# A change to a kernel

A Trainium2 kernel in Tile. Each change is traced through the code before it is run; then its result is given, and at the end why.

## The inputs

From the reference program:

~~~python
D_MODEL = 1024
BATCH = 1
SEQ = 1024
DEPTH = 2
GRID_W = 64
CTX_LEN = 256
W_A = 256
H_A = 4
DH_A = 64
HGRN_CHUNK = 16
W_B = 384
H_B = 4
DH_B = 96
MLSTM_CHUNK = 64
W_C = 384
H_C = 6
DH_C = 64
WIN_ROWS = 8
WIN_COLS = 16
W_MIX = W_A + W_B + W_C
ROPE_BASE = 10000.0
EPS = 1e-6
SPLITS = (('a_q', W_A), ('a_ff', W_A), ('a_fb', W_A), ('a_i', W_A), ('a_z', W_A),
          ('b_q', W_B), ('b_k', W_B), ('b_v', W_B), ('b_o', W_B), ('b_z', W_B), ('b_g', 4 * H_B),
          ('c_q', W_C), ('c_k', W_C), ('c_v', W_C), ('c_z', W_C))
P_IN = 5 * W_A + 5 * W_B + 4 * H_B + 4 * W_C
kernel_name = 'hybrid_hgrn2_mlstm_natten_block'
_drawn_inputs = setup_inputs
def setup_inputs(seed: int = 0) -> dict:
    key = jax.random.key(seed)
    ks = jax.random.split(key, 16)
    nrm = jax.random.normal
    f32 = jnp.float32
    gate_b = jnp.concatenate([0.1 * nrm(ks[12], (DEPTH, 2, H_B), f32),
                              3.0 + 0.5 * nrm(ks[13], (DEPTH, 2, H_B), f32)], axis=1)
    return {
        'x': nrm(ks[0], (BATCH, SEQ, D_MODEL), f32),
        'c': nrm(ks[1], (BATCH, D_MODEL), f32),
        'ctx': nrm(ks[2], (BATCH, CTX_LEN, D_MODEL), f32),
        'c_ctx': nrm(ks[3], (D_MODEL,), f32),
        'w_mod': 0.5 * D_MODEL ** -0.5 * nrm(ks[4], (DEPTH, D_MODEL, 3 * D_MODEL), f32),
        'b_mod': 0.02 * nrm(ks[5], (DEPTH, 3 * D_MODEL), f32),
        'g_pre': 1.0 + 0.02 * nrm(ks[6], (DEPTH, D_MODEL), f32),
        'g_post': 1.0 + 0.02 * nrm(ks[7], (DEPTH, D_MODEL), f32),
        'w_in': D_MODEL ** -0.5 * nrm(ks[8], (DEPTH, D_MODEL, P_IN), f32),
        'w_out': W_MIX ** -0.5 * nrm(ks[9], (DEPTH, W_MIX, D_MODEL), f32),
        'hgrn_lb': 0.5 * nrm(ks[10], (DEPTH, 2, W_A), f32),
        'hgrn_gn': 1.0 + 0.02 * nrm(ks[11], (DEPTH, W_A), f32),
        'mlstm_gate_b': gate_b,
        'mlstm_gn': 1.0 + 0.02 * nrm(ks[14], (DEPTH, W_B), f32),
        'na_rpb': 0.02 * nrm(ks[15], (DEPTH, H_C, 2 * WIN_ROWS - 1, 2 * WIN_COLS - 1), f32),
    }
def setup_inputs(seed=0):
    import zlib
    import numpy as np
    out = dict(_drawn_inputs(seed))
    spreads = {}
    factors = {'g_pre': 3.484,
     'g_post': 6.747,
     'hgrn_lb': 4.275,
     'hgrn_gn': 8.0,
     'mlstm_gn': 8.0,
     'na_rpb': 8.0}
    for name, (base, spread) in spreads.items():
        noise = np.random.default_rng([zlib.crc32(name.encode()), seed]).standard_normal(out[name].shape)
        drawn = base * np.exp(spread * noise) if base else spread * noise
        out[name] = __import__('jax').numpy.asarray(drawn.astype(out[name].dtype))
    for name, factor in factors.items():
        out[name] = (out[name] * factor).astype(out[name].dtype)
    return out
~~~

## The kernel

This version passes the check below. Parts that the changes do not touch are left out, as marked.

~~~python
import math
from itertools import zip_longest
from contextlib import ExitStack, nullcontext
import numpy as np
import concourse.bass as bass
import concourse.tile as tile
from concourse import mybir
F32 = mybir.dt.float32
F32R = mybir.dt.float32r
U8 = mybir.dt.uint8
BF16 = mybir.dt.bfloat16
AF = mybir.ActivationFunctionType
ALU = mybir.AluOpType
PSUM = bass.MemoryType.PSUM
DRAM = bass.MemoryType.DRAM
P = 128
D = 1024
KD = 8
T = 1024
TC = 256
TA = T + TC
PR = 4000
NT = TA // P
NCX = TC // P
LA = 64
NCH = TA // LA
# ... lines 27 to 30 left out
HB, DB = 4, 96
HA, DA = 4, 64
HC, DC = 6, 64
LEVELS = (1, 2, 4, 8, 16, 32)
KC0 = (0, 8, 24, 40)
KCW = (24, 32, 32, 24)
NWIN = 12 * 32
WW = 608
MT = 36
ORDER = ("p0 p1 v q0 p2 f0 f1 p3 q1 f2 f3 G0 G1 e0 G2 c0 d0 G3 e1 G4 c1 d1 e2 G5 c2 d2 G6 G7 W",) * 2
ORDER = ORDER[0] + "".join(f" o{t}" for t in range(10)), ORDER[1] + "".join(f" o{t}" for t in range(2, 10))
PC0 = 50
HG = [sum(1 << 3 * k + g for g in range(3) for k in range(8) if c[g] >> k & 1) for c in ((0, 127, 85), (0, 255, 85))]
PB = 2
S0 = 3
# ... lines 46 to 52 stand in the diff
    with ctx:
        _build(ctx, tc, nc, I, out, dbg, upto)
def _build(ctx, tc, nc, I, out, dbg, upto):
    pool = lambda name, bufs, **k: ctx.enter_context(tc.tile_pool(name=name, bufs=bufs, **k))
    cst = pool("cst", 1)
    sm = pool("sm", 2)
    wp = pool("wp", 7)
    hxp = pool("hxp", 1)
    wk = pool("wk", 1)
    pp = pool("pp", 2, space=PSUM)
    pb = pool("pb", 2, space=PSUM)
    pm = pool("pm", 2, space=PSUM)
    dr = pool("dr", 1, space=DRAM)
    V, A, G, PE = nc.vector, nc.scalar, nc.gpsimd, nc.tensor
    def wt(i, shape, name, dtype=F32):
        return wk.tile(shape, dtype, tag=f"s{i}", name=name)
    def wpt(tag, name, dtype=F32):
        return wp.tile([P, WW], dtype, tag=tag, name=name, bufs={"wh": 7, "wl": 6, "wr": 2}[tag])
    def tqt(name, n=512):
        return sm.tile([P, n], F32, tag="tq", name=name, bufs=3)
    def ahead(n):
        return tc.high_priority(offset=n) if n else nullcontext()
    x1d = dr.tile([TA, D], F32, name="x1d")
    yTd = [dr.tile([D, TA], F32, name=f"yTd{l}") for l in range(2)]
    gTd = [dr.tile([D, TA], F32, name=f"gTd{l}") for l in range(2)]
    ggd = [dr.tile([KD, 2, P], F32, name=f"ggd{l}") for l in range(2)]
    qsd = [dr.tile([2 * P, TA], F32, name=f"qsd{l}") for l in range(2)]
    fsd = [dr.tile([2, HA, P, TA], F32, name=f"fsd{l}") for l in range(2)]
    vsd = [dr.tile([2, P, NT, P], F32, name=f"vsd{l}") for l in range(2)]
    rwd = [dr.tile([8, TA], F32, name=f"rwd{l}") for l in range(2)]
# ... lines 83 to 89 left out
    def load_x(l, t):
        x = wt(XS[l][t], [P, D], f"xi{l}_{t}")
# ... lines 92 to 97 left out
    ones = cst.tile([P, LA], F32, name="ones")
# ... lines 99 to 104 left out
    A.activation(cth, cc, AF.Tanh, scale=0.5)
    V.scalar_tensor_tensor(cc, cth, 1.0, cc, op0=ALU.add, op1=ALU.mult)
    V.tensor_scalar(cc, cc, 0.5, None, op0=ALU.mult)
# ... lines 108 to 115 left out
    lmask = cst.tile([P, len(LEVELS), LA], U8, name="lmask")
# ... lines 117 to 123 left out
    V.memset(lk[:, 0], -math.log(2.0))
# ... lines 125 to 127 left out
    A.activation(sp, sp, AF.Ln, bias=1.0)
    V.scalar_tensor_tensor(sp, dd, 0.0, sp, op0=ALU.min, op1=ALU.subtract)
    V.tensor_tensor(dd, sp, dd, op=ALU.subtract)
    V.tensor_scalar(lk[:, 1], dd, -math.log(2.0), None, op0=ALU.add)
# ... lines 132 to 134 left out
    def constants():
        nc.sync.dma_start(rot0, I["rot0"])
        nc.sync.dma_start(rot1, I["rot1"])
        t = tqt("lmaskf")[:, 0:len(LEVELS) * LA].rearrange("p (l t) -> p l t", t=LA)
# ... lines 139 to 146 left out
    for l in range(2):
        mv.append(cst.tile([P, 2, KD, 2], F32, name=f"mv{l}"))
        gm.append(cst.tile([P, KD, 2], F32, name=f"gm{l}"))
# ... lines 150 to 152 left out
        A.activation(dst, src, AF.Identity, bias=bmod[:, l, j:j + 1], scale=gpp[:, l, s - 1, k:k + 1] if s else 1.0)
    def gate_row(l):
        ps = pm.tile([P, 512], F32, tag="pm", name=f"gmps{l}")
        PE.transpose(ps[0:2 * KD, 0:P], gm[l].rearrange("p k w -> p (k w)"), ident)
        gr = sm.tile([2 * KD, P], F32, tag="On", name=f"gr{l}", bufs=1)
        V.tensor_copy(gr, ps[0:2 * KD, 0:P])
        nc.sync.dma_start(ggd[l].rearrange("k w c -> (k w) c"), gr)
    def silu_row(dst, th):
        A.activation(th, dst, AF.Tanh, scale=0.5)
        V.scalar_tensor_tensor(dst, th, 1.0, dst, op0=ALU.add, op1=ALU.mult)
        V.tensor_scalar(dst, dst, 0.5, None, op0=ALU.mult)
    def dots(dst, w, rows, junk):
        for i, r in enumerate(rows):
# ... lines 166 to 172 left out
            rows = sm.tile([P, 2, RQ], F32, tag="tg", name=f"crows{i0}", bufs=1)
# ... lines 174 to 191 left out
    pace = [0.0, math.inf]
    def spare(n):
        for _ in range(n):
# ... lines 195 to 202 left out
    def norm(l, t, x):
        if l == 0:
            junk = pb.tile([P, D], F32, tag="pb", name=f"xj{l}_{t}") if t < 6 else wt(10, [P, D], f"xj{l}_{t}")
# ... lines 206 to 208 left out
    class Hx:
        def __init__(self, l, xns):
            self.l, self.xns, self.parts = l, xns, {}
        def tiles(self, k):
            if k not in self.parts:
                self.parts[k] = [hxp.tile([P, TA], F32R, tag=f"h{c}{k}", name=f"h{c}{self.l}_{k}") for c in "hl"]
# ... lines 215 to 217 left out
        def transposes(self, k, t0, n, ps=None):
            if ps is None:
                nm = f"hxps{self.l}_{t0}_{k}"
                ps = pb.tile([P, D], F32, tag="pb", name=nm) if n > 4 or k % 2 else pm.tile([P, 512], F32, tag="pm", name=nm)
# ... lines 222 to 224 left out
        def spread(self, k, t0, n, ps=None):
# ... lines 226 to 230 left out
            sc, sh = mv[l][:, 1, k, w:w + 1], mv[l][:, 0, k, w:w + 1]
            for c0 in range(0, n * P, 512):
                N = min(512, n * P - c0)
                s = slice(t0 * P + c0, t0 * P + c0 + N)
                nm = f"hf{l}_{t0}_{c0}_{k}"
                if t0 == 0:
                    fu = tqt(nm)
                elif k % 2:
                    fu = wk.tile([P, 5, P], F32, tag=f"h{k // 2 % 2}", name=nm).rearrange("p a b -> p (a b)")
                else:
                    fu = sm.tile([P, NWIN + TC], F32, tag="RB", name=nm)
                A.activation(fu[:, :N], ps[:, c0:c0 + N], AF.Identity, scale=sc, bias=sh)
                V.tensor_copy(hh[:, s], fu[:, :N])
                (G if HG[l] >> k * 3 + TG.index((t0, n)) & 1 else V).tensor_tensor(hl[:, s], fu[:, :N], hh[:, s].bitcast(F32), op=ALU.subtract)
        def spreads(self, k):
            nm = f"hxps{self.l}_0_{k}"
            if k % 2:
                ps = pb.tile([P, D], F32, tag="pb", name=nm)
                pss = [ps[:, 0:512], ps[:, 512:D]]
            else:
                pss = [pm.tile([P, 512], F32, tag="pm", name=f"{nm}_{i}") for i in range(2)]
            for g, ps in zip(TG, pss):
                self.transposes(k, *g, ps)
            for g, ps in zip(TG, pss):
                self.spread(k, *g, ps)
    ev = [EV]
    clk = [0.0]
    def mm(out, lhsT, rhs, start=True, stop=True):
        n = math.prod(rhs.shape[1:])
# ... lines 260 to 267 left out
    def split(raw, wh, wl, eng=None):
        A.activation(wh, raw, AF.Copy)
        (eng or G).tensor_tensor(wl, raw, wh.bitcast(F32), op=ALU.subtract)
    pre = {}
    def load_w(slab, per, n, name, first=False):
        ws = []
        for i in range(KD // per):
            wl = wpt("wl", f"wl{name}_{i}", F32R)
            wh = wpt("wh", f"wh{name}_{i}", F32R)
            raw = (sm.tile([P, NWIN + TC], F32, tag="RB", name=f"wr{name}_{i}") if first and i > 1
                   else wpt("wr", f"wr{name}_{i}"))
            nc.sync.dma_start(raw[:, :per * n], slab[:, i * per * n:(i + 1) * per * n])
            split(raw[:, :per * n], wh[:, :per * n], wl[:, :per * n])
            for j in range(per):
                ws.append((wh[:, j * n:(j + 1) * n], wl[:, j * n:(j + 1) * n]))
# ... lines 283 to 285 left out
        ps = pp.tile([P, 512], F32, tag="pp", name=f"pp{name}_{t0}")
# ... lines 287 to 294 left out
    def proj_cm(hx, slab, groups, evac, name, m=P):
        ws = load_w(slab, 4, m, name)
        for (t0, N) in groups:
            ps = yield from cm_group(hx, ws, t0, N, m, name)
            with ahead(ev[0]):
                evac(t0, N, ps)
    def proj_tm(hx, slab, n, tiles, evac, name, lead=None, side=iter(())):
# ... lines 302 to 310 left out
        if lead:
# ... lines 312 to 317 left out
            for ps, t, _, _ in two:
                with ahead(ev[0]):
                    evac(t, ps)
        for a in tiles:
            if lead and a[0] in (2, 3):
                if a[0] == 2:
                    ps2 = pb.tile([P, 1024], F32, tag="pb", name=f"pp{name}_2")
# ... lines 325 to 333 left out
            with ahead(ev[0]):
# ... lines 335 to 337 left out
    def gate_unit(l, j, hx):
# ... lines 339 to 341 left out
        for t0, N in (LATG if l == 1 else ALLG):
            z = tqt(f"gz{l}_{j}_{t0}")
            if wo:
                ps = yield from cm_group(hx, wo, t0, N, P, f"Go{l}_{j}")
                with ahead(ev[0]):
                    A.activation(z[:, :N], ps[:, :N], AF.Tanh, scale=0.5)
            ps = yield from cm_group(hx, wz, t0, N, P, f"Gz{l}_{j}")
            with ahead(ev[0]):
# ... lines 350 to 358 left out
    S, done, at = {}, set(), {}
    def lockstep(gens, width):
        todo, ready = list(gens), {}
        while todo or ready:
            while todo and len(ready) < width:
                ready[todo.pop(0)] = clk[0]
            g = min(ready, key=ready.get)
            if ready[g] > clk[0]:
                yield ready[g] - clk[0]
            lag = next(g, None)
            if lag is None:
                del ready[g]
            else:
                ready[g] = clk[0] + lag
    late = []
    def flushing(gen):
        for lag in gen:
            while late and clk[0] >= late[0][0]:
                late.pop(0)[1]()
            yield lag
# ... lines 379 to 406 left out
                    "W": lambda: out_weights(l), "o": lambda: out_tile(l, i)}[k]()
# ... lines 408 to 426 left out
    def mlstm_gates(l):
# ... lines 428 to 431 left out
        for t0, n in TG:
            ps = pm.tile([P, 512], F32, tag="pm", name=f"gct{l}_{t0}")
# ... lines 434 to 439 left out
        for i, R in enumerate((ig, fg)):
            V.tensor_scalar(R, R, gbr[:, l, i:i + 1], None, op0=ALU.add)
        t1 = wt(8, [MT, TA], f"gt1{l}")
        b = wt(9, [MT, TA], f"gb{l}")
        m = wt(10, [MT, TA], f"gm{l}")
        V.scalar_tensor_tensor(t1, fg, -1.0, fg, op0=ALU.mult, op1=ALU.min)
        A.activation(t1, t1, AF.Exp)
        A.activation(t1, t1, AF.Ln, bias=1.0)
        lf = fg
        V.scalar_tensor_tensor(lf, fg, 0.0, t1, op0=ALU.min, op1=ALU.subtract)
        f, w = slice(0, 4), slice(32, 36)
        V.tensor_tensor_scan(b, rst, lf, 0.0, op0=ALU.mult, op1=ALU.add)
        V.tensor_tensor_scan(b[w][:, ::-1], rst[w][:, ::-1], lf[w][:, ::-1], 0.0, op0=ALU.mult, op1=ALU.add)
        V.tensor_tensor_scan(m, lf, ig, 0.0, op0=ALU.add, op1=ALU.max)
# ... lines 454 to 456 left out
        bL, mE, mP, aC, dM = [sm.tile([MT, NT], F32, tag=n_, name=f"{n_}{l}", bufs=1) for n_ in ("bL", "mE", "mP", "aC", "dM")]
# ... lines 458 to 466 left out
        V.tensor_tensor(dM, bL, mE, op=ALU.subtract)
        V.tensor_tensor(aC, dM, mP, op=ALU.add)
        A.activation(aC, aC, AF.Exp)
        g = ig
        V.tensor_tensor(g, ig, b, op=ALU.subtract)
        V.tensor_tensor(b, b, m, op=ALU.subtract)
        E = t1
        G.tensor_tensor(v3(E), v3(b), mP[:, :, None].to_broadcast([MT, NT, P]), op=ALU.add)
        A.activation(E, E, AF.Exp)
# ... lines 476 to 478 left out
        A.activation(m, m, AF.Exp, scale=-1.0)
# ... lines 480 to 483 left out
        yield WAIT["gate"]
        cols = []
        for i, rr in enumerate((g, EW, m, E)):
            ps = pm.tile([P, 512], F32, tag="pm", name=f"gcp{l}_{i}")
# ... lines 488 to 493 left out
            cols.append(cl)
# ... lines 495 to 497 left out
    def mlstm_proj(l, h, hx):
# ... lines 499 to 501 left out
        if h == 0:
            GC = S["gc"] = wt((12, 10)[l], [P, NT, P], f"GC{l}")
# ... lines 504 to 508 left out
        Q = wt(par, [P, NT, DB], f"Q{l}_{h}")
        K = wt(par + 1, [P, NT, DB], f"K{l}_{h}")
        Vx = wt(par + 2, [P, NT, DB + 2], f"Vx{l}_{h}")
# ... lines 512 to 520 left out
        yield from proj_tm(hx, I["wB"][l, h - 1] if h else I["wB0"][l], n, [(t, DB if t < y0 else 0, n) for t in range(NT)], evac, f"B{l}_{h}", lead, side)
        S["p", h] = Q, K, Vx
    def lead0(hx):
        xs, ws = hx.xns, []
        def load(b):
            for q in range(4):
                ws.append(hxp.tile([P, D], F32, tag=f"h{'hl'[q % 2]}{2 * b + q // 2}", name=f"wm0_{b}_{q}"))
            for q in (2, 0, 3, 1):
                nc.sync.dma_start(ws[4 * b + q], I["w_first"][b, q])
        def mod_row(b):
            n = D // 4
            ps = pm.tile([P, 512], F32, tag="pm", name=f"modr{b}")
# ... lines 533 to 535 left out
            with ahead(ev[0]):
                A.activation(row[0:2, 0:n], ps[0:2, 0:n], AF.Copy)
            return row
        def mods(b, row):
            ps = pm.tile([P, 512], F32, tag="pm", name=f"modt{b}")
            for i in range(2):
                tr(ps[:, 2 * i:2 * i + 2], row[0:2, i * P:(i + 1) * P])
            with ahead(ev[0]):
                for i in range(2):
                    mod_done(0, KD + 2 * b + i, ps[:, 2 * i:2 * i + 2])
            for i in range(2):
                acc = sm.tile([P, 2], F32, tag="acc", name=f"acc{b}_{i}", bufs=4)
                dots(acc, ws[4 * b + 2 + i], rows, wt(10, [P, D], f"dj{b}_{i}"))
                mod_done(0, 2 * b + i, acc)
        load(0)
# ... lines 551 to 555 left out
        load(1)
        rows = []
        for w in range(2):
            cb = wt(10, [P, KD, P], f"cb{w}")
            V.tensor_copy(cb, cc[:, :, w:w + 1].to_broadcast([P, KD, P]))
            ps = pb.tile([P, D], F32, tag="pb", name=f"crow{w}")
            for i in range(KD):
                mm(ps[:, i * P:(i + 1) * P], cb[:, i, :], ident)
            r = wt((0, 2)[w], [P, D], f"crow{w}")
            A.activation(r, ps, AF.Copy)
            rows.append(r)
# ... lines 567 to 571 left out
        for b in range(2, 4):
            load(b)
        for b in range(4):
            for g, pool_, w in ((TG[0], pm, 256), (TG[1], pb, 512)):
                ps = pool_.tile([P, 2 * w], F32, tag=pool_.name, name=f"hxps0_{g[0]}_{b}")
                pss = [hx.transposes(2 * b + i, *g, ps[:, w * i:w * i + w]) for i in range(2)]
                for i in range(2):
                    hx.spread(2 * b + i, *g, pss[i])
# ... lines 580 to 592 left out
    def lead1(hx):
# ... lines 594 to 596 left out
        yield from range(KD)
    def mlstm_rotary(l, h):
        Q, K, _ = S["p", h]
        for j, X in enumerate((K, Q)):
            TM = wt(11, [P, 8, DB], f"TM{l}_{h}_{j}")
            vx = lambda a: a.rearrange("p t (x s f) -> p t x s f", x=2, s=2)
            sv, tv = vx(X[:, NCX:]), vx(TM)
# ... lines 604 to 610 left out
    def mlstm_decay(l, h):
# ... lines 612 to 614 left out
        for d in range(2):
            sg = 1 if d == 0 else -1
            w = wt((6, 12)[d], [P, NT, P], f"RB{l}_{h}_{d}")
            wv = w[:, y0:]
            nc.sync.dma_start(wv.rearrange("p c t -> p (c t)"), rwd[l][HB * d + h, y0 * P:].unsqueeze(0).to_broadcast([P, TA - y0 * P]))
# ... lines 620 to 622 left out
            D.append(w)
    def mlstm_head(l, h):
# ... lines 625 to 628 left out
        (_, ewcol, emcol, ecol), ab = S["g"]
        if ("rot", h) not in S:
# ... lines 631 to 633 left out
        D = S["D", h]
        qT = wt(7, [DB, TA], f"qT{l}_{h}")
        kT = wt(8, [DB, TA], f"kT{l}_{h}")
        for t0, n in TG:
            if t0 < y0:
                continue
            for X, dst, sc in ((Q, qT, DB ** -0.5), (K, kT, 1.0)):
                ps = pm.tile([P, 512], F32, tag="pm", name=f"qkT{l}_{h}_{t0}_{sc == 1.0}")
                for t in range(t0, t0 + n):
                    tr(ps[0:DB, (t - t0) * P:(t - t0 + 1) * P], X[:, t, :])
                A.activation(dst[:, t0 * P:(t0 + n) * P], ps[0:DB, :n * P], AF.Copy, scale=sc)
            yield WAIT["qkT"]
        Cs = [wt(9 + i, [DB, NT // 2, 2, DB + 2], f"Cs{l}_{h}_{i}") for i in range(2)]
# ... lines 647 to 650 left out
        nxt = dict(zip(ORDB, ORDB[1:]))
        for c in range(NT):
            vw = wk.tile([P, 2, DB + 2], F32, tag=f"h{c % 2}", name=f"vw{l}_{h}_{c}")
            V.tensor_tensor(vw[:, :, 0:W1], Vx[:, c, None, 0:W1].to_broadcast([P, 2, W1]),
                            ewcol[:, c, :, h:h + 1].to_broadcast([P, 2, W1]), op=ALU.mult)
            ps = pm.tile([P, 512], F32, tag="pm", name=f"ups{l}_{h}_{c}")
# ... lines 657 to 666 left out
        for c, nx in zip(ORDB[1:], ORDB[2:]):
            V.scalar_tensor_tensor(C(nx, 1), C(c, 1), ab[0:DB, HB + h, c:c + 1], C(nx, 1), op0=ALU.mult, op1=ALU.add)
        for t0, n in TG:
            if t0 < y0:
                continue
            ps = pm.tile([P, 512], F32, tag="pm", name=f"st{l}_{h}_{t0}")
# ... lines 673 to 679 left out
        def rotate_next():
            if h + 1 < HB and f"p{h + 1}" in done and ("rot", h + 1) not in S:
                S["rot", h + 1] = True
                mlstm_rotary(l, h + 1)
        rotate_next()
        if h == HB - 1:
            for u in ("q0", "f0"):
                yield u
            hgrn_load(l, 0)
        H = wt(par, [P, NT, DB], f"H{l}_{h}")
        ssq = sm.tile([P, NT], F32, tag="ssq", name=f"ssq{l}_{h}")
        def store(t0, c1):
            n = (c1 - t0) * P
            ps = pm.tile([P, 512], F32, tag="pm", name=f"yBp{l}_{h}_{t0}")
            for t in range(t0, c1):
                tr(ps[0:DB, (t - t0) * P:(t - t0 + 1) * P], H[:, t, :])
            yT = tqt(f"yB{l}_{h}_{t0}")[0:DB, 0:n]
            A.activation(yT, ps[0:DB, 0:n], AF.Copy)
            nc.sync.dma_start(yTd[l][256 + h * DB:256 + (h + 1) * DB, t0 * P:c1 * P], yT)
            if c1 == NT:
                done.add(f"b{h}")
        for c0 in range(y0, NT, 2):
            ps = pb.tile([P, 1024], F32, tag="pb", name=f"ov{l}_{h}_{c0}")
            o = ps.rearrange("p (c x d v) -> p c x d v", c=2, x=2, d=2)[:, :, :, :, 0:W1]
            nu = sm.tile([P, 2, 2, DB + 2], F32, tag="RB", name=f"nu{l}_{h}_{c0}")
# ... lines 705 to 725 left out
            if c1 in (2, 6, 10):
                late.append((clk[0] + WAIT["yB"], lambda t0=max(c1 - 4, 0), c1=c1: store(t0, c1)))
            rotate_next()
            yield WAIT["ov"]
        if h + 1 < HB:
            mlstm_decay(l, h + 1)
            if ("rot", h + 1) not in S:
                yield f"p{h + 1}"
                rotate_next()
                yield WAIT["rot"]
    def hgrn_v(l, hx):
        def evac_v(t, ps):
            v = tqt(f"av{l}_{t}")
            A.activation(v[:, 0:256], ps[:, 0:256], AF.Copy)
            nc.sync.dma_start(vsd[l].rearrange("i p t c -> p t i c")[:, t], v[:, 0:256].rearrange("p (i c) -> p i c", i=2))
        yield from proj_tm(hx, I["wA"][l], 256, [(t, 0, 256) for t in range(NT)], evac_v, f"Av{l}")
    def hgrn_q(l, p, hx):
# ... lines 743 to 745 left out
            V.scalar_tensor_tensor(tz[:, :N], tz[:, :N], 1.0, ps[:, :N], op0=ALU.add, op1=ALU.mult)
            nc.sync.dma_start(qsd[l][p * P:(p + 1) * P, t0:t0 + N], tz[:, :N])
        yield from proj_cm(hx, I["wcm"][l, 4 + p], LATG if l == 1 else ALLG, evac_q, f"Aq{l}_{p}")
    def hgrn_f(l, h, hx):
        nm = f"{l}_{h}"
        def evac_f(t0, N, ps):
            s = slice(t0, t0 + N)
            th, e = [tqt(f"{n_}{nm}_{t0}") for n_ in ("ft", "fe")]
            A.activation(th[:, :N], ps[:, :N], AF.Tanh, scale=0.5)
            A.activation(e[:, :N], th[:, :N], AF.Abs)
            A.activation(ps[:, :N], ps[:, :N], AF.Relu)
            A.activation(ps[:, :N], ps[:, :N], AF.Exp, scale=-1.0, bias=lk[:, l, h:h + 1])
            V.scalar_tensor_tensor(e[:, :N], e[:, :N], 1.0, ps[:, :N], op0=ALU.add, op1=ALU.mult)
            V.tensor_scalar(th[:, :N], th[:, :N], fa[:, l, h:h + 1], fb[:, l, h:h + 1], op0=ALU.mult, op1=ALU.add)
# ... lines 760 to 770 stand in the diff
            G.memset(KQ[w, 0:tok0], 0.0)
            G.memset(QK[f, 0:tok0], 0.0)
        nc.sync.dma_start(KQ[f], fsd[l][0, h, 0:64])
        nc.sync.dma_start(QK[w], fsd[l][0, h, 64:128])
        nc.sync.dma_start(KQ[w, tok0:], q)
        nc.sync.dma_start(QK[f, tok0:], q)
        nc.sync.dma_start(FG, fsd[l][1, h])
    def hgrn_head(l, h):
        last = l == 1
        y0 = NCX if last else 0
        tok0 = y0 * P
        f, w = slice(0, 64), slice(64, 128)
# ... lines 783 to 794 stand in the diff
                cs = slice((2 * t + e) * LA, (2 * t + e + 1) * LA)
                o = 512 * d + (t - y0) * LA // 2
                mm(ps[64 * e:64 * e + 64, o:o + LA // 2].rearrange("p (n m) -> p n m", m=m), (KQ, QK)[d][(f, w)[d], cs],
                   (QK, KQ)[d][(f, w)[d], cs].rearrange("p (n s m) -> p n s m", s=2, m=m)[:, :, 1 - d, :])
            for d in range(2):
# ... lines 800 to 814 stand in the diff
            ta, tb = [vw(FG, s_)[:, :, 0:1] for s_ in range(2)]
            for X, s_, d in ((KQ, 0, tb), (QK, 1, ta)):
                x = vw(X, s_)
                V.tensor_tensor(x, x, d.to_broadcast([P, TA // (2 * m), m]), op=ALU.mult)
            V.tensor_tensor(ta, ta, tb, op=ALU.mult)
            yield WAIT["gr"]
# ... lines 821 to 827 stand in the diff
                for ps, X, r in zip(pss, (KQ, QK), (f, w)):
                    tr(ps[:, t * LA:(t + 1) * LA], X[r, (t0 + t) * P:(t0 + t + 1) * P], r)
            for ps, r in zip(pss, (f, w)):
# ... lines 831 to 837 stand in the diff
        orders = (list(range(NCH)), [3, 2, 1, 0] + list(range(NCH - 1, 3, -1)))
        for t0, n in ((0, 2), (2, 8)):
            ups = {}
            if not t0:
                while clk[0] < at.get("upc", 0.0):
                    yield at["upc"] - clk[0]
                at["upc"] = clk[0] + WAIT["upc"]
            if t0:
                ps = pb.tile([P, 1024], F32, tag="pb", name=f"up{nm}_{t0}")
                banks = [ps[:, 0:512], ps[:, 512:1024]]
            else:
                banks = [pm.tile([P, 512], F32, tag="pm", name=f"up{nm}_{t0}_{e}") for e in range(2)]
            for t in range(n):
                for e in range(2):
                    r = slice(64 * e, 64 * e + 64)
                    ups[2 * (t0 + t) + e] = u = banks[e][:, t * LA:(t + 1) * LA]
                    mm(u, kt[r, t0 + t, :], Vt[r, t0 + t, hs])
            for j in range(2 * t0, min(2 * (t0 + n), NCH - 1)):
                for r, o in ((f, orders[0]), (w, orders[1])):
                    c, nx = o[j], o[j + 1]
                    if j == 0:
                        V.tensor_copy(Sx[r, nx, :], ups[c][r])
                    else:
                        V.scalar_tensor_tensor(Sx[r, nx, :], Sx[r, c, :], dec[r, c:c + 1], ups[c][r], op0=ALU.mult, op1=ALU.add)
            yield WAIT["up"] if t0 else WAIT["upc"]
# ... lines 863 to 869 stand in the diff
                continue
            ps = pm.tile([P, 512], F32, tag="pm", name=f"op{nm}_{t0}")
            for part in range(2):
                if part and t0:
                    yield WAIT["st"]
                for t in range(t0, t0 + n):
                    for e in range(2):
                        c = 2 * t + e
                        es = slice(64 * e, 64 * e + 64)
                        o = ps[es, (t - t0) * 64:(t - t0 + 1) * 64]
                        if part:
                            mm(o, QK[:, c * LA:(c + 1) * LA], Sx[:, c, :], False, t == t0 + n - 1)
# ... lines 882 to 900 stand in the diff
                continue
            ps = pm.tile([P, 512], F32, tag="pm", name=f"yAp{l}_{p}_{t0}")
            for t in range(t0, t0 + nn):
                tr(ps[:, (t - t0) * P:(t - t0 + 1) * P], O2[:, t, :])
            A.activation(yT[:, t0 * P:(t0 + nn) * P], ps[:, :nn * P], AF.Copy)
        nc.sync.dma_start(yTd[l][p * P:(p + 1) * P, tok0:], yT[:, tok0:])
        done.add(f"A{p}")
    CWID = sum(KCW)
    CO = [TC + 8 * sum(KCW[:i]) for i in range(4)]
    VS = ((1, 2, 11, 12),) * 3
    HS = [slice(64 * i, 64 * i + 64) for i in range(2)]
    def natten_k(l, p, hx):
        kh, kl = [wt((0, 8)[i], [P, TA], f"ck{l}_{p}_{i}", F32R) for i in range(2)]
        def evk(t0, N, ps):
            s = slice(t0, t0 + N)
            A.activation(kh[:, s], ps[:, :N], AF.Copy, scale=DC ** -0.5)
            V.scalar_tensor_tensor(kl[:, s], ps[:, :N], DC ** -0.5, kh[:, s].bitcast(F32), op0=ALU.mult, op1=ALU.subtract)
        yield from proj_cm(hx, I["wcm"][l, 6 + 3 * p + 1], ALLG, evk, f"Ck{l}_{p}")
        S["k", p] = kh, kl
    def natten_v(l, p, hx):
        cv = S["cv", p] = [wt((4, 5)[i], [P, TC + 8 * CWID], f"cv{l}_{p}_{i}") for i in range(2)]
        def evv(t0, N, ps):
# ... lines 923 to 926 left out
            for cb, w in enumerate(KCW):
                dst = cv[t0 // 768][:, CO[cb]:CO[cb] + 8 * w].rearrange("p (r c) -> p r c", c=w)
                (V.tensor_copy if cb % 2 else lambda o_, i_: A.activation(o_, i_, AF.Copy))(dst, src[:, :, KC0[cb]:KC0[cb] + w])
        yield from proj_cm(hx, I["wcm"][l, 6 + 3 * p + 2], ALLG, evv, f"Cv{l}_{p}")
    def natten_q(l, p, hx):
        qs = [wt((6, 7)[i], [P, TA], f"cq{l}_{p}_{i}", F32R) for i in range(2)]
        def evq(t0, N, ps):
# ... lines 934 to 942 left out
            done.add(f"d{p}_{(t0 - TC) // 512 if t0 else None}")
        S["q", p] = qs
        yield from proj_cm(hx, I["wcm"][l, 6 + 3 * p + 0], LATG if l == 1 else ALLG, evq, f"Cq{l}_{p}")
    def natten_vt(l, p):
        cv = S["cv", p]
        VTt = S["vt", p] = [wt(i, [P, 5, 2, 2, DC], f"VT{l}_{p}_{i}", F32R) for i in VS[p]]
        for i, cbs in ((0, None), (0, (0, 3)), (0, (1, 2)), (1, (0, 3)), (1, (1, 2))):
            ps = pm.tile([P, 512], F32, tag="pm", name=f"vtp{l}_{p}_{i}_{cbs}")
            w = 4 * KCW[cbs[0]] if cbs else P
            o = [CO[cb] + m * w for cb in cbs for m in range(2)] if cbs else [0, P]
            if i and cbs[0] == 0:
                yield WAIT["vtp"]
            for m, o_ in enumerate(o):
# ... lines 956 to 964 left out
        done.add(f"vt{p}")
    def natten_pair(l, p):
        last = l == 1
        (kh, kl), (qh, ql), VTt = S["k", p], S["q", p], S["vt", p]
        lat = lambda a: a[:, TC:].rearrange("p (r c) -> p r c", c=GRID)
        yCs = {}
        if p == 2:
            S["yC"] = wt(4, [P, TA], f"yC{l}")
        dst = yTd[l][640 + p * P:640 + (p + 1) * P]
        win = lambda cb, rg: VTt[2 * (rg // 2) + (cb in (1, 2))][:, 2 * (cb >= 2) + rg % 2]
        class Block:
            def __init__(self, rb, cb):
                self.rb, self.cb, self.nm = rb, cb, f"{l}_{p}_{rb}_{cb}"
                q0 = cb * P if rb is None else TC + 512 * rb + P * cb
                self.q = slice(q0, q0 + P)
                self.w = 0 if rb is None else KCW[cb]
                self.nk, self.wk4 = 12 * self.w, 4 * self.w
            def scores(self):
                nm, nk, rb, cb = self.nm, self.nk, self.rb, self.cb
                self.S2, bias, self.ps = [], [], []
                ps = self.ps
                for i in range(2):
                    self.S2.append(wk.tile([P, 5 * P], F32, tag=f"h{i}", name=f"S2{nm}_{i}"))
                    bias.append(sm.tile([P, NWIN + TC], F32, tag="RB", name=f"bias{nm}_{i}") if nk else None)
                    if nk:
                        nc.sync.dma_start(bias[i][:, 0:nk + TC], I["rpb"][l, 2 * p + i, 3 * rb + (0, 1, 1, 2)[cb], :, 0:nk + TC])
                    ps.append(pb.tile([P, 1024], F32, tag="pb", name=f"sc{nm}_{i}"))
                for a, k, st, sp in ((qh, kh, True, False), (qh, kl, False, False), (ql, kh, False, True)):
                    for i, hs in enumerate(HS):
                        mm(ps[i][:, 512:512 + TC], a[hs, self.q], k[hs, 0:TC], st, sp)
                    for i, hs in enumerate(HS if nk else ()):
                        mm(ps[i][:, 512 - nk:512], a[hs, self.q], lat(k)[hs, 4 * rb:4 * rb + 12, KC0[cb]:KC0[cb] + self.w], st, sp)
                nmx = sm.tile([P, 2], F32, tag="nmx", name="nmx" + nm, bufs=4)
                den = sm.tile([P, 2], F32, tag="den", name="den" + nm, bufs=4)
                for i, S2 in enumerate(self.S2):
# ... lines 1000 to 1010 left out
            def context(self):
                ps = pm.tile([P, 512], F32, tag="pm", name="tc" + self.nm)
                self.Pc = wt(3, [P, 4, 2, P], "Pc" + self.nm, F32R)
# ... lines 1014 to 1017 left out
            def window(self, i):
                if not self.nk:
                    return
                ps = pm.tile([P, 512], F32, tag="pm", name=f"tw{self.nm}_{i}")
                self.Pw.append(wt((10, 9)[i], [P, 3, 2, P], f"Pw{self.nm}_{i}", F32R))
# ... lines 1023 to 1025 left out
            def values(self, nxt):
# ... lines 1027 to 1029 left out
                else:
                    pv = pm.tile([P, 512], F32, tag="pm", name="pv" + self.nm)
                    pvs = [pv[:, 0:256], pv[:, 256:512]]
                n = 5 if nk else 2
                for i in range(2):
                    tiles = [(P, self.Pc[:, 2 * i + j], VTt[j][:, 4]) for j in range(2)]
                    tiles += [(wk4, self.Pw[i][:, j], win(cb, rb + j)) for j in range(3 if nk else 0)]
                    for m, (r, pt, vt) in enumerate(tiles):
                        mm(pvs[i], vt[0:r, i].rearrange("p i d -> p (i d)"),
                           pt[0:r].rearrange("p i q -> p (i q)"), m == 0, m == n - 1)
                o = sm.tile([64, 2, P], F32, tag="On", name="o" + self.nm, bufs=1)
# ... lines 1041 to 1045 left out
                elif cb == 0:
                    yCs[rb] = wpt("wh", f"yTC{self.nm}")
# ... lines 1048 to 1052 left out
                for i, hs in enumerate(HS):
# ... lines 1054 to 1059 left out
                if cb == (1 if rb is None else 3):
                    if p < 2 or dbg:
                        nc.sync.dma_start(dst[:, t0:t0 + n], yC[:, c0:c0 + n])
                    if p == 2:
                        done.add(f"y{rb}")
                        at[f"y{rb}"] = clk[0] + WAIT["y"]
        blocks = [] if last else [Block(None, i) for i in range(NCX)]
        blocks += [Block(rb, cb) for rb in range(2) for cb in range(4)]
        for b, nxt in zip([None] + blocks, blocks + [None]):
            if b:
                b.context()
                b.window(0)
                yield WAIT["t"]
# ... lines 1073 to 1075 left out
            if nxt is blocks[-1]:
                done.add(f"s{p}")
            if b:
                b.window(1)
                yield WAIT["pt"]
                b.values(nxt)
            if nxt:
                yield WAIT["sc"] if b else WAIT["sc0"]
        done.add(f"n{p}")
    def out_weights(l):
        wq = S["w"] = [hxp.tile([P, TA], F32R, tag=f"h{'hl'[i % 2]}{i // 2}", name=f"ow{l}_{i}") for i in range(13)]
# ... lines 1087 to 1091 left out
        for s in range(2):
            for k in range(KD):
# ... lines 1094 to 1097 left out
                for c in range(0, 512, n):
                    pick = lambda rs: next(t[:, o + c - c0:o + c - c0 + n] for (t, o, m), c0 in zip(rs, (0, rs[0][2])) if c0 <= c < c0 + m)
# ... lines 1100 to 1106 left out
        for w in range(2 if l == 0 else 1):
            if w:
                g = [sm.tile([P, 512], F32, tag="tg", name=f"gg{l}_{w}_0", bufs=1), wpt("wh", f"gg{l}_{w}_1")[:, 0:512]]
# ... lines 1110 to 1113 left out
            S["gg"].append(g)
        at["W"] = clk[0] + WAIT["W"]
        return
        yield
    def out_prep(l, t):
# ... lines 1119 to 1121 left out
        yl = hxp.tile([P, KD, P], F32R, tag="hl7", name=f"yl{l}_{t}") if t % 2 else wt(5, [P, KD, P], f"yl{l}_{t}", F32R)
        for s in range(2):
            gr = wpt("wl", f"ygr{l}_{t}_{s}")[:, 0:512].rearrange("p (k t) -> p k t", t=P)
            yr = wpt("wr", f"yr{l}_{t}_{s}")[:, 0:512].rearrange("p (k t) -> p k t", t=P)
            n = 4 - s
            nc.sync.dma_start(gr, kp(gTd[l])[:, 4 * s:4 * s + 4, ts_])
            nc.sync.dma_start(yr[:, 0:n], kp(yTd[l])[:, 4 * s:4 * s + n, ts_])
            V.tensor_tensor(gr[:, 0:n], gr[:, 0:n], yr[:, 0:n], op=ALU.mult)
            h, w = yh[:, 4 * s:4 * s + n], yl[:, 4 * s:4 * s + n]
            A.activation(h, gr[:, 0:n], AF.Copy)
            G.tensor_tensor(w, gr[:, 0:n], h.bitcast(F32), op=ALU.subtract)
        if l == 0 and "n2" in done:
            xo = wt(XS[1][t], [P, D], f"xo{l}_{t}")
# ... lines 1135 to 1140 left out
        S["o", t] = yh, yl, gr, xs, xo
        at[f"t{t}"] = clk[0] + WAIT["prep"]
        done.add(f"t{t}")
    def out_tile(l, t):
        y0 = NCX if l == 1 else 0
        blk = f"y{None if t < NCX else (t - NCX) // 4}"
        yield "W"
        yield f"t{t}"
        yh, yl, gr, xs, xo = S["o", t]
        while l == 0 and "n2" in done and reload:
# ... lines 1151 to 1155 left out
        ps = [pp.tile([P, 512], F32, tag="pp", name=f"u{l}_{t}_{s}") for s in range(2)] if t == y0 else [None] * 2
        if lead:
            u = pb.tile([P, 1024], F32, tag="pb", name=f"u{l}_{t}")
            ps = [u[:, 0:512], u[:, 512:1024]]
        def mms(s, k, part):
            a, i = ((yh, 0), (yh, 1), (yl, 0))[part]
            c0 = 0
            for w, o, n in S["runs"](k, i, s):
                mm(ps[s][:, c0:c0 + n], a[:, k], w[:, o:o + n], st[s], sp[s] == 3 * KD - 1)
                c0 += n
            st[s] = False
            sp[s] += 1
        st, sp = [True, True], [0, 0]
        def fin():
            V.tensor_tensor(gr[:, 3], gr[:, 3], S["yC"][:, t * P:(t + 1) * P], op=ALU.mult)
            A.activation(yh[:, 7], gr[:, 3], AF.Copy)
            V.tensor_tensor(yl[:, 7], gr[:, 3], yh[:, 7].bitcast(F32), op=ALU.subtract)
# ... lines 1173 to 1180 left out
        if t == y0:
            at["f"] = clk[0] + 1.0
            done.add("f")
            yield "f"
        if lead:
            pre["B1_0"] = load_w(I["wB0"][1], 2, 3 * DB + 4 * HB, "B1_0", True)
            for k in range(KD):
                for s in range(2):
                    for part in range(3):
                        mms(s, k, part)
                    if s:
                        while 2 * len(nhx.parts) + 1 < 8 * (k + 1) // 5 and len(nhx.parts) < KD - 2:
# ... lines 1193 to 1196 left out
        for s in range(2):
# ... lines 1198 to 1211 left out
            with ahead(ev[0]):
# ... lines 1213 to 1225 left out
        if l == 0:
            V.tensor_tensor(ssx[:, t:t + 1], s2[:, 0:1], s2[:, 1:2], op=ALU.add)
            if xo is None:
                reload.append(t)
            else:
                nhx.xns[t] = xo
                norm(1, t, xo)
    nhx, reload = Hx(1, [None] * NT), []
    for l in range(2):
        hx = nhx if l else Hx(0, [])
        at.clear()
        S.clear()
        done.clear()
        pace[:] = [6.0, clk[0] + PC0 if l == 0 else math.inf]
        def mixers():
            yield "p0"
# ... lines 1242 to 1258 stand in the diff
            for p in range(3):
                yield f"e{p}"
                if p == 0:
                    yield from hgrn_norm(l, 1)
                yield from natten_vt(l, p)
                yield f"c{p}"
                if p == 2 and l == 0:
                    spare(1000)
                    gate_row(0)
                    gate_row(1)
                if p == 2:
                    done.add("gg")
                yield from natten_pair(l, p)
        with tc.manual_schedule(engines={mybir.EngineType.PE}):
            drive(mixers(), ORDER[l].split())
        if dbg and l == 0:
# ... lines 1275 to 1277 left out
            dbg("yT", yTd[0])
# ... lines 1279 to 1281 left out
def layout(inputs):
# ... lines 1283 to 1307 left out
    wk = w.reshape(2, KD, P, cur)
    def pick(cols):
        return np.ascontiguousarray(wk[:, :, :, cols].transpose(0, 2, 1, 3))
# ... lines 1311 to 1333 left out
    for rb in range(2):
        for ty, cb in enumerate((0, 1, 3)):
# ... lines 1336 to 1350 left out
    for pos in (t // GRID, t % GRID):
        ang = pos.astype(np.float32)[:, None] * inv[None, :]
        tab.append(np.stack([np.cos(ang), np.sin(ang)]).astype(np.float32))
    o["rot0"] = np.ascontiguousarray(tab[0].reshape(2, 8, P, 24).transpose(2, 0, 1, 3))
    o["rot1"] = np.ascontiguousarray(tab[1].reshape(2, 8, P, 24)[:, 0].transpose(1, 0, 2))
    s_, t_ = (ar(P) % LA)[:, None], ar(LA)[None, :]
    lm = np.stack([(s_ // (2 * m) == t_ // (2 * m)) & (s_ // m != t_ // m) for m in LEVELS], axis=1).astype(np.float32)
    o["lmask"] = lm
    rb_ = np.ones((MT, TA), np.float32)
# ... lines 1360 to 1363 left out
def kernel(**inputs):
    import concourse.bacc as bacc
    from concourse.bass_utils import run_bass_kernel_spmd
# ... lines 1367 to 1374 left out
~~~

## The check

Each version is built for the chip and then run in the instruction-level simulator with its race detector on. The run must end, and the outputs must be finite and agree with the reference within bounds. A version can fail by a data race, a semaphore race, a deadlock, NaN or inf, wrong values, a read of memory that it has not written, or a refusal by the build. The simulator fills memory that was never written with NaN and refuses most reads of bytes that still belong to an earlier tile. Tile gives a tile its slot at its first write; tiles of one tag take their slots in the order in which the code first writes them, while other ready work may be reordered; a deadlock over slots is found when the kernel is built.

## Change 1, to the kernel above

~~~diff
--- before.py
+++ after.py
@@ -46,7 +46,7 @@
 SE = 2
 EV = 3500
 NEED = {"p2": ("b0",), "p3": ("b1",), "e0": ("A0",), "c0": ("o1",), "d0": ("o1",), "G4": ("o1",), "e1": ("vt0",), "c1": ("s0",), "d1": ("s0",), "e2": ("vt1",), "c2": ("s1",), "d2": ("s1",), "G7": ("s1",), "W": ("c2", "d2", "e2", "G7", "gg")} | {f"o{t}": ("W",) for t in range(10)}
-WAIT = {"gate": 28.0, "rot": 14.0, "qkT": 0.8, "ov": 1.4, "yB": 9.0, "load": 8.0, "gr": 4.0, "ktp": 1.5, "up": 8.0, "upc": 3.0, "yA": 9.0, "vtp": 0.5, "sc": 1.2, "sc0": 3.0, "t": 0.3, "pt": 1.2, "W": 8.0, "prep": 8.0, "st": 6.0, "y": 2.0}
+WAIT = {"gate": 28.0, "rot": 14.0, "qkT": 0.8, "ov": 1.4, "yB": 9.0, "load": 8.0, "gr": 4.0, "ktp": 1.5, "up": 8.0, "upc": 3.0, "yA": 9.0, "vtp": 0.5, "sc": 1.2, "sc0": 3.0, "t": 0.3, "pt": 1.2, "W": 8.0, "prep": 8.0, "gd": 4.0, "st": 6.0, "y": 2.0}
 def build(tc, I, out, dbg=None, upto="all"):
     nc = tc.nc
     ctx = ExitStack()
@@ -760,11 +760,11 @@
             nc.sync.dma_start(fsd[l][0, h, :, s], e[:, :N])
             nc.sync.dma_start(fsd[l][1, h, :, s], th[:, :N])
         yield from proj_cm(hx, I["wcm"][l, h], ALLG, evac_f, f"Af{nm}")
+    HSL = ((0, 1, 2), (6, 7, 8), (9, 12, 10), (6, 7, 8))
     def hgrn_load(l, h):
         tok0 = TC if l == 1 else 0
-        i = h % 2
         nm = f"{l}_{h}"
-        KQ, QK, FG = S["A", h] = [wt(6 * i + j, [P, TA], f"{n_}{nm}") for j, n_ in enumerate(("KQ", "QK", "FG"))]
+        KQ, QK, FG = S["A", h] = [wt(HSL[h][j], [P, TA], f"{n_}{nm}") for j, n_ in enumerate(("KQ", "QK", "FG"))]
         f, w = slice(0, 64), slice(64, 128)
         q = qsd[l][h * 64:(h + 1) * 64, tok0:]
         if tok0:
@@ -783,12 +783,11 @@
         nm = f"{l}_{h}"
         p, i = divmod(h, 2)
         hs = slice(64 * i, 64 * i + 64)
+        if p:
+            while not all(u in done for u in (f"q{p}", f"f{h}")) or i and f"x{h - 2}" not in done:
+                yield 1.0
+            hgrn_load(l, h)
         KQ, QK, FG = S["A", h]
-        AT = wk.tile([P, NT, LA], F32, tag=f"h{i}", name=f"AT{nm}")
-        if i == 0:
-            vt = wt((4, 3)[p], [P, NT, P], f"Vt{l}_{p}")
-            nc.sync.dma_start(vt, vsd[l][p])
-            S["V", p] = [vt]
         def gram(m, li):
             ps = pb.tile([P, 1024], F32, tag="pb", name=f"gr{nm}_{li}")
             for t, e, d in ((t, e, d ^ e) for t in range(y0, NT) for d in range(2) for e in range(2)):
@@ -800,15 +799,25 @@
                 v4 = lambda a: a.rearrange("p t (n s m) -> p t n s m", s=2, m=m)[:, :, :, 1 - d, :]
                 src = ps[:, 512 * d:512 * d + (NT - y0) * LA // 2].rearrange("p (t n m) -> p t n m", n=LA // (2 * m), m=m)
                 V.copy_predicated(v4(AT[:, y0:, :]), v4(lmask[:, li:li + 1, :].to_broadcast([P, NT - y0, LA])), src)
-        E = wt(((9, 12), (9, 10))[p][i], [P, TA], f"E{nm}")
+        if p and i:
+            yield WAIT["load"]
+        while p and f"x{h - 2}" not in done:
+            yield 1.0
+        E = wt((5, 11, 11, 0)[h], [P, TA], f"E{nm}")
         V.tensor_tensor(E[:, tok0:], KQ[:, tok0:], QK[:, tok0:], op=ALU.mult)
+        for X, r in ((QK, f), (KQ, w)):
+            V.tensor_tensor(X[r, tok0:], X[r, tok0:], FG[r, tok0:], op=ALU.mult)
+        yield WAIT["gd"]
+        AT = wk.tile([P, NT, LA], F32, tag=f"h{i}", name=f"AT{nm}")
         ps = pb.tile([P, 1024], F32, tag="pb", name=f"gd{nm}")
         for t in range(y0, NT):
             mm(ps[:, (t - y0) * LA:(t - y0 + 1) * LA], E[:, t * P:(t + 1) * P], ones)
         A.activation(AT[:, y0:, :], ps[:, 0:(NT - y0) * LA].rearrange("p (c t) -> p c t", t=LA), AF.Copy)
-        for X, r in ((QK, f), (KQ, w)):
-            V.tensor_tensor(X[r, tok0:], X[r, tok0:], FG[r, tok0:], op=ALU.mult)
-        yield WAIT["gr"]
+        if i == 0:
+            vt = wt((4, 11)[p], [P, NT, P], f"Vt{l}_{p}")
+            nc.sync.dma_start(vt, vsd[l][p])
+            S["V", p] = [vt]
+        yield 1.0
         for li, m in enumerate(LEVELS):
             gram(m, li)
             vw = lambda a, s_: a.rearrange("p (n s m) -> p n s m", s=2, m=m)[:, :, s_, :]
@@ -821,7 +830,7 @@
         done.add(f"g{h}")
         dec = sm.tile([P, NCH], F32, tag="dec", name=f"dec{nm}")
         V.tensor_copy(dec, FG[:, ::LA])
-        kt = wt(6 * i + 2, [P, NT, P], f"Kt{nm}")
+        kt = wt(HSL[h][2], [P, NT, P], f"Kt{nm}")
         for t0, n in ((0, 2), (2, 8)):
             pss = [pm.tile([P, 512], F32, tag="pm", name=f"ktp{nm}_{t0}_{d}") for d in range(2)]
             for t in range(n):
@@ -831,7 +840,7 @@
                 A.activation(kt[:, t0:t0 + n, r], ps[:, 0:n * LA].rearrange("p (t c) -> p t c", c=LA), AF.Copy)
             yield WAIT["ktp"]
         A.activation(QK[w, tok0:], KQ[w, tok0:], AF.Copy)
-        Sx = wt(6 * i, [P, NCH, LA], f"S{nm}")
+        Sx = wt(HSL[h][0], [P, NCH, LA], f"S{nm}")
         G.memset(Sx[f, 0, :], 0.0)
         G.memset(Sx[w, 3, :], 0.0)
         Vt = S["V", p][0]
@@ -863,7 +872,7 @@
         while f"g{h ^ 1}" not in done:
             yield 1.0
         if len(S["V", p]) == 1:
-            S["V", p].append(wt((5, 10)[p], [P, NT, P], f"O2{l}_{p}"))
+            S["V", p].append(wt((5, 1)[p], [P, NT, P], f"O2{l}_{p}"))
         Vt, O2 = S["V", p]
         for t0, n in ((0, 2), (2, 8)):
             if t0 < y0:
@@ -882,19 +891,22 @@
                         else:
                             mm(o, AT[es, t, :], Vt[es, t, hs], t == t0, False)
             A.activation(O2[:, t0:t0 + n, hs], ps[:, :n * 64].rearrange("p (t v) -> p t v", v=64), AF.Copy)
+        done.add(f"x{h}")
     def hgrn_norm(l, p):
+        while any(f"x{2 * p + i}" not in done for i in range(2)):
+            yield 1.0
         y0 = NCX if l == 1 else 0
         tok0 = y0 * P
         O2 = S["V", p][1]
         n = NT - y0
-        SQ = wt((11, 3)[p], [P, NT, P], f"SQA{l}_{p}")
+        SQ = wt(3, [P, NT, P], f"SQA{l}_{p}")
         G.tensor_tensor(SQ[:, y0:], O2[:, y0:], O2[:, y0:], op=ALU.mult)
         ssq = sm.tile([P, 2 * NT], F32, tag="ssqA", name=f"ssqA{l}_{p}")
         V.tensor_reduce(ssq[:, 2 * y0:], SQ[:, y0:].rearrange("p t (h v) -> p (t h) v", v=64), axis=mybir.AxisListType.X, op=ALU.add)
         r = rstd_of(ssq[:, 2 * y0:], 2 * n, 1.0 / DA, 256.0 * EPS, f"A{l}_{p}")
         O2v = O2[:, y0:].rearrange("p t (h v) -> p (t h) v", v=64)
         V.tensor_tensor(O2v, O2v, r[:, :, None].to_broadcast([P, 2 * n, 64]), op=ALU.mult)
-        yT = wt((11, 3)[p], [P, TA], f"yTA{l}_{p}")
+        yT = wt(3, [P, TA], f"yTA{l}_{p}")
         yield WAIT["yA"]
         for t0, nn in TG:
             if t0 < y0:
@@ -1242,17 +1254,13 @@
             yield from mlstm_gates(l)
             for h in range(HB):
                 yield from flushing(mlstm_head(l, h))
-            for p in range(2):
-                for u in ("v", f"q{p}", f"f{2 * p}", f"f{2 * p + 1}"):
-                    yield u
-                if p:
-                    hgrn_load(l, 2)
-                hgrn_load(l, 2 * p + 1)
-                if not p:
-                    yield WAIT["load"]
-                pace[1] = math.inf
-                ev[0] = PR + 300
-                yield from flushing(lockstep([hgrn_norm(l, 0)] * p + [hgrn_head(l, 2 * p), hgrn_head(l, 2 * p + 1)], 2 + p))
+            for u in ("v", "q0", "f0", "f1"):
+                yield u
+            hgrn_load(l, 1)
+            yield WAIT["load"]
+            pace[1] = math.inf
+            ev[0] = PR + 300
+            yield from flushing(lockstep([hgrn_head(l, 0), hgrn_head(l, 1), hgrn_head(l, 2), hgrn_norm(l, 0), hgrn_head(l, 3)], 3))
             ev[0] = EV
             done.add("o1")
             pace[:] = 4.0, clk[0]
~~~

### Trace

1. The hunks, in order.
- WAIT gains "gd": pacing only.
- hgrn_load: tags of KQ, QK, FG come from HSL; head 2 moves from s0,s1,s2 to s9,s12,s10.
- hgrn_head top: heads 2 and 3 load themselves after a poll of `done`; AT and Vt creation move down.
- E moves to tags s5, s11, s11, s0; the FG multiplies move ahead of the gd matmuls; AT (h0/h1) is created later; Vt1 goes from s3 to s11.
- kt uses HSL[h][2], Sx uses HSL[h][0].
- O2 of pair 1 moves from s10 to s1.
- `x{h}` markers; hgrn_norm polls them; SQ and yT use s3 for both pairs.
- mixers: one lockstep of width 3 over head0, head1, head2, norm0, head3.

2. The pool `wk` has bufs=1, so every tag is one slot. A new tile's first write needs all readers of the earlier tile finished. A cycle arises if such a reader needs the new tile, or sits behind it on PE, whose order `manual_schedule` fixes.

3. Emission order. `lockstep` starts head0, head1, head2. Head 2 polls for q1 and f2, calls hgrn_load(l,2), then loops on `x0`. norm0 enters when the first generator ends, head3 when the second ends. Heads 0 and 1 both end: each polls only `g{h^1}`, which the other sets after its gram levels. Head 3 polls q1, f3 and x1. Can head 2, stuck on g3, keep head 3 out? After heads 0 and 1 end the set is head2, norm0, head3, which is three entries. The yields of 1.0 return to `drive`, whose body is left out; q1, f2, f3 have no NEED entry. No emission stall follows.

4. Head 2's load into s9, s12, s10. Earlier owners: `Cs = wt(9 + i)` of mlstm head 3, decay `w` on s12, and GC on s12 (l=0) or s10 (l=1). All mlstm_head generators are exhausted before the lockstep, so their readers are emitted earlier. Before the change, E0 and E1 took s9 and s12 at the same point. For s10: Cs of head 3 must already follow GC in l=1, so s10 is free too. The late `store` reads H on tag `par` (line left out) and comes out through `flushing`.

5. That late store matters for s3 (SQ0). H sits on `par`; Q, K, Vx on par, par+1, par+2. hgrn_load(l,0) takes s0..s2 during head 3, so head 3's par is 3: H on s3, K on s4, Vx on s5. E0 on s5 follows Vx, whose last readers lie in the emitted ov loop. SQ0 on s3 comes after x0 and x1, well beyond the 9.0 delay, and Vt1 and SQ1 formerly followed there. No cycle with H.

6. Tag s11 sequence: TM, E1, E2, Vt1. E1's only readers are its gd matmuls, emitted after a 4.0 yield; E2 comes after x0, far later. Vt1's DMA is emitted after E2's gd matmuls. Vt1 is read by heads 2 and 3. Head 3's E is on s0, so nothing takes s11 in between. Next owner is VTt (VS includes 11) in natten_vt, after the lockstep. The chain is acyclic.

7. Tag s0: KQ0, Sx0, E3, then natten kh. Sx0 is last read in head 0's `part` matmuls. E3 is written after `x1`. Is x0 then emitted? Head 3 enters only when two generators have ended; norm0 needs x0 and x1, head 2 needs g3, which head 3 sets, so those two are heads 0 and 1. Closed by lockstep's width.

8. Tags h0/h1. AT2 is created after `x0`, AT3 after `x1`; AT0's last reads precede `done.add("x0")`. Between creation and the write `A.activation(AT[:, y0:, :] ...)` there is no yield. `gram` is a closure and reads AT at call time, after its assignment, so the name resolves.

9. kt and Sx reuse. kt2 on s10 follows FG2, last read by `V.tensor_copy(dec, FG[:, ::LA])` just before. Sx2 on s9 follows KQ2, last read by `A.activation(QK[w, tok0:], KQ[w, tok0:])`, emitted before the memsets. Head 3 on s6..s8 follows Sx1, QK1, kt1, with the load after x1. Shapes: [P,20,64] and [P,10,128] fp32 are both 5120 bytes, equal to [P,TA].

10. O2 of pair 1 on s1 follows QK0, finished at x0. O2 of pair 0 on s5 follows E0. O2_1 is read by hgrn_norm(l,1) in the natten loop before `natten_vt(l,0)` creates VTt on s1. The printed `cv` tiles use s4 and s5: e0 needs "A0", set at the end of norm0, after the reads of O2_0, and Vt0's readers end at x0, x1. e0 may now start during heads 2 and 3, which use neither s4 nor s5. c0 and d0 (s0, s8, s6, s7) need "o1". yT0 on s3 follows SQ0 after the reduce; SQ1 follows the yT0 DMA. Pc on s3 comes later. The tags in the gate units are left out; G0..G3 run alongside and the printed lines show only tqt there. `dots` junk through `spare` is left out as well; `pace[1] = math.inf` is set before the lockstep, which appears to stop it, unconfirmed.

11. Values. E is written before the FG multiplies in VectorE program order, a write-after-read that Tile tracks; the gd matmuls read only E, as before. `Vt = S["V", p][0]` for head 3: is it set by head 2 in time? Head 2 sets it 4.0 after x0; head 3 starts after x1 with an 8.0 load wait, and reads it six levels later. For head 1, head 0 runs in step. Set in time.

12. First writes: KQ, QK, FG fully loaded or memset as before; dec and ssq tags have two slots. dec2 follows dec0 (read before x0), dec3 follows dec1. fsd and qsd writes are emitted before the loads, since the load polls `done`, assuming `drive` marks unit names there; mlstm's `f"p{h + 1}" in done` shows it does.

13. PSUM. pb and pm have two slots. Do tiles live across a yield? The `op` tile (pm) is held across `yield WAIT["st"]` for t0=2. Pairs 0/1 and 2/3 can each hold one. Meanwhile a third generator may ask for pm. While heads 0 and 1 hold both, head 2 is polling x0 and uses no PSUM. When head 0 ends, norm0 polls x1; head 2 writes E, yields 4.0, then uses pb. While heads 2 and 3 are skewed: head 2 holds one pm in `op` across 6.0 while head 3 needs two pm at once (ktp, or upc banks)? Head 2 starts `op` after g3. It then does t0=0 without yield and t0=2 part 0, yielding 6.0. Head 3, just past g3, at once emits ktp for t0=0 before it yields 1.5, so before head 2 resumes.

14. Then head 2 resumes within 1.0 and holds op tile A with part 1 unemitted. At 1.5 head 3 emits ktp t0=2: `pss` has two pm tiles, written alternately per t, copied out only after all t. The first takes the free slot; the second needs A's slot. A is released only after part 1 matmuls, emitted later on PE in fixed order. PE blocks at the second transpose, behind which sit A's matmuls: a cycle. This needs head 2 to be already polling g3. Head 3 lags by about 8 plus the x1 to x0 gap; head 2's tail after g2 takes 1.5+1.5+3+8 = 14 plus clock. If the lag is under 14, head 2 reaches `op` later: at g2+14, while head 3 at g3+3 (about g2+11) emits upc banks (two pm, no yield while held), then at +3 a pb tile. The window is narrow and hinges on clk values that are left out.

15. Weighing. Tag chains close in steps 4 to 12. The open risk is the pm cycle of step 14. With lag L of about 8 to 12, head 3's double-pm emissions fall at L, L+1.5, L+3 after g2, plus matmul time; head 2's hold spans about 14 to 20. For L above roughly 11 they overlap. Head 2 begins at x0, head 3 at x1+8, and x1 trails x0 by about 3 through the `upc` stagger, giving L near 11 to 12. Head 3's upc then lands close to 14 to 15, at the edge or inside the hold. The forecast leans to a slot deadlock found at build.

Verdict before the run: it deadlocks (chance of passing: 45 in 100).

### Result

The version deadlocked.

~~~text
DeadlockException: Deadlock detected!
Tile crows768_7494 (needed by I-7495, InstDMACopy from kernel.py::175) is waiting for a slot of tag 'tg' of pool 'sm' (bufs=1); all of that tag's slots are held by crows512_4032.
Tile bias0_0_0_1_0_7697 (needed by I-7698, InstDMACopy from kernel.py::1002) is waiting for a slot of tag 'RB' of pool 'sm' (bufs=2); all of that tag's slots are held by bias0_0_0_0_0_7597, bias0_0_0_0_1_7601.
Tile S0_3_6857 (needed by I-6858, InstMemset from kernel.py::844) is waiting for a slot of tag 's6' of pool 'wk' (bufs=1); all of that tag's slots are held by KQ0_3_5862.
Tile wm1_10_512_7154 (needed by I-7155, InstDMACopy from kernel.py::181) is waiting for a slot of tag 'wl' of pool 'wp' (bufs=6); all of that tag's slots are held by wlGo0_3_0_6606, wlGo0_3_1_6612, wlGz0_3_0_6618, wlGz0_3_1_6624, wlGz0_5_0_7062, wlGz0_5_1_7068.
Tile wrCq0_0_0_7409 (needed by I-7410, InstDMACopy from kernel.py::279) is waiting for a slot of tag 'wr' of pool 'wp' (bufs=2); all of that tag's slots are held by wrCk0_0_0_7287, wrCk0_0_1_7293.
Tile whCk0_0_0_7286 (needed by I-7289, InstActivation from kernel.py::269) is waiting for a slot of tag 'wh' of pool 'wp' (bufs=7); all of that tag's slots are held by whGo0_3_0_6607, whGo0_3_1_6613, whGz0_3_0_6619, whGz0_3_1_6625, whGz0_5_0_7063, whGz0_5_1_7069, wm1_12_512_7190.
Tile ktp0_3_2_1_6828 (needed by I-6830, InstMatmult from kernel.py::267) is waiting for a slot of tag 'pm' of pool 'pm' (bufs=2); all of that tag's slots are held by ktp0_3_2_0_6827, op0_2_2_6810.
If the tiles on a line above must be live at the same time, raise bufs= for their tag or give some of them another tag.
  line 1379, in kernel: with tile.TileContext(nc, schedule_with_timeline_sim=True) as tc:
~~~

## Trying a fix

Step 14 found it: `ktp0_3_2_1` needs a `pm` slot, and the two are held by its partner `ktp0_3_2_0` and by `op0_2_2`, which head 2 keeps across `WAIT["st"]`. The `g` marker lets head 2 go too early, so the wait must cover head 3's updates.

~~~diff
--- before.py
+++ after.py
@@ -870,5 +870,6 @@
                         V.scalar_tensor_tensor(Sx[r, nx, :], Sx[r, c, :], dec[r, c:c + 1], ups[c][r], op0=ALU.mult, op1=ALU.add)
             yield WAIT["up"] if t0 else WAIT["upc"]
-        while f"g{h ^ 1}" not in done:
+        done.add(f"up{h}")
+        while f"up{h ^ 1}" not in done:
             yield 1.0
         if len(S["V", p]) == 1:
~~~

Each head of a pair now marks itself only after its `ktp` and `up` tiles, and neither opens an `op` tile before both marks, so at most two `op` tiles meet in the two `pm` slots. Neither mark depends on the other head's `op`, so the polls end; head 3 enters once heads 0 and 1 finish. Remaining risks are a fault hidden behind this one, the single `pm` tiles of `hgrn_norm`, and left-out tag users; these seem smaller than the closed cycle. Chance of passing: 77 in 100.

The patched version passed the check.

The run confirms that the patched version passes in the simulator; it was not run on a chip. The wait is more than the fault needs: the last `up` bank already sits in `pb`, yet the mark follows that stage's final yield. It gives up overlapping one head's `op` with its partner's `ktp` and `up`. Copying out each `ktp` tile before the next would bring that stage down to one slot, but may not be enough alone: the two `pm` banks of head 3's first `up` stage are also held at once and can fall inside the same hold.

## Why change 1 failed

The rule is a count: under a fixed PE order, at each point of the emission, the tiles of a PSUM tag that suspended generators hold across a yield with matmuls still to be emitted, plus the tiles that the running one must hold at once before it can copy any out, may not exceed the slots of the tag. It comes from `pm` having bufs=2 and from `tc.manual_schedule(engines={mybir.EngineType.PE})`, which keeps the later matmuls behind the blocked transpose.

The same `ktp` lines stood in the kernel before the change; there both heads of a pair started together, and likely each had finished `ktp` long before the other reached `op`.

On a chip. The build stops while the instructions are being ordered, so no program exists and nothing reaches a chip.

The trace in hindsight. Step 14 decided it. Step 15 then drifted, putting the lag at "near 11 to 12" and leaning on upc; the message shows the `ktp` tiles for t0=2 colliding, so head 2 had passed its g3 poll before head 3 resumed from its first `yield WAIT["ktp"]`, which by step 15's own count needs a lag of about 12.5 or more. Step 14's "The window is narrow" understated it too, and its "This needs head 2 to be already polling g3" is too strict: head 2 need only open its `op` tile for t0=2 before head 3 resumes from that yield. That estimate rested on left-out clk values.

Step 13 holds in "While heads 0 and 1 hold both, head 2 is polling x0 and uses no PSUM": `x0` is set only after head 0's last `op` matmuls and copy. Whether `drive` units alongside use pm stands partly in left-out lines. Steps 5, 10 and 12 rested on left-out lines (`par`, gate tags, `drive`).

To carry over. When a change skews interleaved generators under a fixed PE order, count for each PSUM tag the tiles that suspended generators hold across a yield plus the tiles another can need at once inside that hold, and compare the sum with bufs.
